# A change to a kernel

A Trainium2 kernel in Tile. Each change is traced through the code before it is run; then its result is given, and at the end why.

## The inputs

From the reference program:

~~~python
D_MODEL = 1024
BATCH = 1
SEQ = 512
DEPTH = 1
SB_HEADS = 8
SB_HEAD_DIM = 64
SB_WIDTH = SB_HEADS * SB_HEAD_DIM
SB_BLOCK = 128
POOL_WINDOWS = (2, 4, 8, 16)
POOL_GROUPS = 4
POOL_GROUP_DIM = 64
POOL_WIDTH = POOL_GROUPS * POOL_GROUP_DIM
GM_GROUPS = 4
GM_GROUP_DIM = 64
GM_WIDTH = GM_GROUPS * GM_GROUP_DIM
GM_CHUNK = 128
N_BRANCH = 3
D_FF = 4 * D_MODEL
RMS_EPS = 1e-6
IN_SIZES = (SB_WIDTH, SB_WIDTH, SB_WIDTH, POOL_WIDTH, GM_WIDTH, GM_WIDTH, N_BRANCH * D_MODEL)
D_IN = sum(IN_SIZES)
IN_SPLITS = tuple(int(s) for s in np.cumsum(IN_SIZES)[:-1])
kernel_name = "hybrid_stickbreak_pool_gmlp_block"
_drawn_inputs = setup_inputs
def setup_inputs(seed: int = 0) -> dict:
    key = jax.random.key(seed)
    ks = jax.random.split(key, 18)
    def nrm(k, shape, scale):
        return jax.random.normal(k, shape, jnp.float32) * scale
    def gain(k, shape):
        return 1.0 + 0.05 * jax.random.normal(k, shape, jnp.float32)
    return {
        "x": nrm(ks[0], (BATCH, SEQ, D_MODEL), 1.0),
        "w_in": nrm(ks[1], (DEPTH, D_MODEL, D_IN), D_MODEL ** -0.5),
        "w_pool": nrm(ks[2], (DEPTH, POOL_GROUPS, POOL_GROUP_DIM, POOL_GROUP_DIM), POOL_GROUP_DIM ** -0.5),
        "pool_scale": gain(ks[3], (DEPTH, POOL_WIDTH)),
        "gm_gain": gain(ks[4], (DEPTH, GM_WIDTH)),
        "w_spatial": nrm(ks[5], (DEPTH, GM_GROUPS, GM_CHUNK, GM_CHUNK), GM_CHUNK ** -0.5),
        "b_spatial": gain(ks[6], (DEPTH, GM_GROUPS, GM_CHUNK)),
        "w_br_sb": nrm(ks[7], (DEPTH, SB_WIDTH, D_MODEL), SB_WIDTH ** -0.5),
        "w_br_pool": nrm(ks[8], (DEPTH, POOL_WIDTH, D_MODEL), POOL_WIDTH ** -0.5),
        "w_br_gm": nrm(ks[9], (DEPTH, GM_WIDTH, D_MODEL), GM_WIDTH ** -0.5),
        "w_out": nrm(ks[10], (DEPTH, D_MODEL, D_MODEL), D_MODEL ** -0.5),
        "g_mix_pre": gain(ks[11], (DEPTH, D_MODEL)),
        "g_mix_post": gain(ks[12], (DEPTH, D_MODEL)),
        "g_ff_pre": gain(ks[13], (DEPTH, D_MODEL)),
        "g_ff_post": gain(ks[14], (DEPTH, D_MODEL)),
        "w_ff_in": nrm(ks[15], (DEPTH, D_MODEL, D_FF), D_MODEL ** -0.5),
        "w_ff_out": nrm(ks[16], (DEPTH, D_FF, D_MODEL), D_FF ** -0.5),
    }
def setup_inputs(seed=0):
    import zlib
    import numpy as np
    out = dict(_drawn_inputs(seed))
    spreads = {}
    factors = {'gm_gain': 4.758, 'b_spatial': 3.078}
    for name, (base, spread) in spreads.items():
        noise = np.random.default_rng([zlib.crc32(name.encode()), seed]).standard_normal(out[name].shape)
        drawn = base * np.exp(spread * noise) if base else spread * noise
        out[name] = __import__('jax').numpy.asarray(drawn.astype(out[name].dtype))
    for name, factor in factors.items():
        out[name] = (out[name] * factor).astype(out[name].dtype)
    return out
~~~

## The kernel

This version passes the check below.

~~~python
from contextlib import ExitStack
from itertools import chain
import concourse.bass as bass
import concourse.tile as tile
from concourse import mybir
from concourse._compat import with_exitstack
from concourse.masks import make_identity
F32 = mybir.dt.float32
F32R = mybir.dt.float32r
BF16 = mybir.dt.bfloat16
I32 = mybir.dt.int32
AF = mybir.ActivationFunctionType
ALU = mybir.AluOpType
PSUM = bass.MemoryType.PSUM
P = 128
T = 512
D = 1024
NT = T // P
KD = D // P
HEADS = 8
DH = 64
FF = 4096
EPS = 1e-6
GELU_C = 0.044715
GELU_S = 1.5957691216057308
C_Q, C_K, C_V, C_P, C_U, C_GV, C_G = 0, 512, 1024, 1536, 1792, 2048, 2304
CHUNK = 1024
AHEAD = 3
ORDERED = True
NO_SYNC = mybir.DependencyInfo(mybir.DependencyClass.NoSync, mybir.DependencyReason.DATA)
RAW, HL = 3, 6
FILLS = (2, 1, 2, 6)
WARM = 13
V_ORDER = [("x", 0), ("w",), (0, 0), ("x", 1), ("w",), (0, 1), (1, 0), (1, 1), ("w",), (0, 2), (1, 2),
           ("x", 2), (2, 0), (2, 1), (2, 2), ("w",), (0, 3), (1, 3), (2, 3), ("x", 3), (3, 0), (3, 1),
           (3, 2), (3, 3)]
@with_exitstack
def trunk_layer(ctx: ExitStack, tc: tile.TileContext, x, w_in, w_pool, pool_scale, gm_gain,
                w_spatial, b_spatial, w_br_sb, w_br_pool, w_br_gm, w_out, g_mix_pre,
                g_mix_post, g_ff_pre, g_ff_post, w_ff_in, w_ff_out, out):
    nc = tc.nc
    x2 = x[0]
    o2 = out[0]
    cst = ctx.enter_context(tc.tile_pool(name="cst", bufs=1))
    wp = ctx.enter_context(tc.tile_pool(name="wp", bufs=1))
    sb = ctx.enter_context(tc.tile_pool(name="sb", bufs=1))
    sm = ctx.enter_context(tc.tile_pool(name="sm", bufs=4))
    RINGS = {"main": 18, "out": 16, "tmp": 12, "nb": 2, "be": 2, "a": 4}
    def slot(ring, name, dt=F32):
        return sb.tile([P, T], dt, name=name, tag=ring, bufs=RINGS[ring])
    last = []
    def pe(op, *args, **kw):
        i = op(*args, **kw).ins
        if ORDERED and last:
            tc.add_manual_dep(i, last[0].name, NO_SYNC, reason="order of the program")
        last[:] = [i]
    w_in_k = w_in[0].rearrange("(k p) n -> p k n", p=P)
    w_out_k = w_out[0].rearrange("(k p) n -> p k n", p=P)
    ff_in_k = w_ff_in[0].rearrange("(k p) n -> p k n", p=P)
    ff_out_k = w_ff_out[0].rearrange("(k p) n -> p k n", p=P)
    br_sb_k = w_br_sb[0].rearrange("(k p) n -> p k n", p=P)
    br_pool_k = w_br_pool[0].rearrange("(k p) n -> p k n", p=P)
    br_gm_k = w_br_gm[0].rearrange("(k p) n -> p k n", p=P)
    plan = []
    def plan_cols(w, c0, n=256):
        first = len(plan)
        for k in range(0, w.shape[1], CHUNK // n):
            plan.append([w[:, k:k + CHUNK // n, c0:c0 + n]])
        return range(first, len(plan))
    use = {}
    use["v"] = plan_cols(w_in_k, C_V, 512)
    def plan_qk(hp):
        for n, w0 in (("q", C_Q), ("k", C_K)):
            plan.append([w_in_k[:, :, w0 + hp * P:w0 + hp * P + P]])
            use[n, hp] = range(len(plan) - 1, len(plan))
    plan_qk(0)
    plan_qk(1)
    use["u"] = plan_cols(w_in_k, C_U)
    plan_qk(2)
    use["gv"] = plan_cols(w_in_k, C_GV)
    plan_qk(3)
    use["p"] = plan_cols(w_in_k, C_P)
    PARTS = 2
    def plan_part(dd):
        for b in (1, 2):
            use["g", b, dd] = plan_cols(w_in_k, C_G + b * D + dd * 256)
        use["br", dd] = range(len(plan), len(plan) + 1)
        plan.append([br_pool_k[:, :, dd * 256:dd * 256 + 256],
                     br_gm_k[:, :, dd * 256:dd * 256 + 256]])
    for dd in range(PARTS):
        plan_part(dd)
    for dd in range(KD // 2):
        if dd >= PARTS:
            plan_part(dd)
        use["g", 0, dd] = plan_cols(w_in_k, C_G + dd * 256)
        use["sb", dd] = range(len(plan), len(plan) + 1)
        plan.append([br_sb_k[:, :, dd * 256:dd * 256 + 256]])
    for hf in range(2):
        use["wo", hf] = plan_cols(w_out_k, hf * 512, 512)
    NB = 4
    FT = FF // P // NB
    for b in range(NB):
        for f in range(0, FT, 2):
            use["f1", b, f] = plan_cols(ff_in_k, (b * FT + f) * P)
        for hf in range(2):
            use["f2", b, hf] = plan_cols(ff_out_k[:, b * FT:(b + 1) * FT, :], hf * 512, 512)
    loaded, made = [], []
    def load_chunk():
        raw = wp.tile([P, CHUNK], F32, name="raw", bufs=RAW)
        at = 0
        for v in plan[len(loaded)]:
            _, a, b = v.shape
            nc.sync.dma_start(raw[:, at:at + a * b].rearrange("p (a b) -> p a b", a=a), v)
            at += a * b
        loaded.append(raw)
    def split_chunk():
        raw = loaded[len(made)]
        hi = wp.tile([P, CHUNK], F32R, name="whi", bufs=HL)
        lo = wp.tile([P, CHUNK], F32R, name="wlo", bufs=HL)
        nc.scalar.copy(hi, raw)
        nc.vector.tensor_sub(lo, raw, hi.bitcast(F32))
        at = 0
        outs = []
        for v in plan[len(made)]:
            _, a, b = v.shape
            outs.append(tuple(t[:, at:at + a * b].rearrange("p (a b) -> p a b", a=a)
                              for t in (hi, lo)))
            at += a * b
        made.append(outs)
        if len(loaded) < len(plan):
            load_chunk()
    class Weights:
        def __init__(self, key, part=0, keep=True):
            self.chunks, self.part, self.keep = use[key], part, keep
            self.tiles = [(i, k) for i in self.chunks
                          for k in range(plan[i][part].shape[1])]
        def __len__(self):
            return len(self.tiles)
        def __getitem__(self, k):
            i, j = self.tiles[k]
            live = self.chunks.start if self.keep else i
            while len(made) < min(len(plan), i + 1 + AHEAD, live + HL):
                split_chunk()
            h, l = made[i][self.part]
            return h[:, j, :], l[:, j, :]
    def split(src, hi, lo, scale=None):
        if scale is None:
            nc.scalar.copy(hi, src)
            nc.vector.tensor_sub(lo, src, hi.bitcast(F32))
        else:
            nc.scalar.activation(hi, src, AF.Copy, scale=scale)
            nc.vector.scalar_tensor_tensor(lo, src, scale, hi.bitcast(F32), ALU.mult,
                                           ALU.subtract)
    def mm3(ps, left, right, first, last):
        (lh, ll), (rh, rl) = left, right
        pe(nc.tensor.matmul, ps, lhsT=lh, rhs=rh, start=first, stop=False)
        pe(nc.tensor.matmul, ps, lhsT=lh, rhs=rl, start=False, stop=False)
        pe(nc.tensor.matmul, ps, lhsT=ll, rhs=rh, start=False, stop=last)
    def cut(pair, s):
        return pair[0][:, s], pair[1][:, s]
    def rstd(ssq, n, name):
        v = sm.tile([P, 1], F32, name=name + "v")
        nc.vector.tensor_scalar(v, ssq, 1.0 / n, EPS, ALU.mult, ALU.add)
        r = sm.tile([P, 1], F32, name=name + "r")
        nc.gpsimd.tensor_tensor(r, v, mhalf, ALU.pow)
        return r
    def rstd2(two, name):
        s = sm.tile([P, 1], F32, name=name + "s")
        nc.vector.tensor_add(s, two[:, 0:1], two[:, 1:2])
        return rstd(s, D, name)
    def square_sum(src, acc):
        nc.scalar.activation(slot("tmp", "junk"), src, AF.Square, accum_out=acc)
    def norm(xt, gain):
        two = sm.tile([P, 2], F32, name="n2")
        for g in range(2):
            square_sum(xt[g], two[:, g:g + 1])
        r = rstd2(two, "n")
        hn = []
        for g in range(2):
            hn.append(slot("tmp", "hn"))
            nc.vector.scalar_tensor_tensor(hn[g], xt[g], r, gain[g], ALU.mult, ALU.mult)
        return hn
    def transpose_to(hn, hT, t, banks):
        for g in range(2):
            pt = banks(g).rearrange("p (j t) -> p j t", j=4)
            for j in range(4):
                pe(nc.tensor.transpose, pt[:, j, :], hn[g][:, j * P:(j + 1) * P], ident)
            ks, ts_ = slice(4 * g, 4 * g + 4), slice(t * P, (t + 1) * P)
            split(pt, hT[0][:, ks, ts_], hT[1][:, ks, ts_])
    def load_x(t, ring):
        xt = [slot(ring, "xt") for _ in range(2)]
        for g in range(2):
            nc.sync.dma_start(xt[g], x2[t * P:(t + 1) * P, g * T:(g + 1) * T])
        return xt
    def bcast_row(src, tiles):
        for g, t in enumerate(tiles):
            n = t.shape[1]
            nc.sync.dma_start(
                t, src[g * n:(g + 1) * n].rearrange("(o n) -> o n", o=1).broadcast_to([P, n]))
        return tiles
    psum = ctx.enter_context(tc.tile_pool(name="psum", bufs=1, space=PSUM))
    def bank(tag, name, dt=F32):
        return psum.tile([P, T], dt, name=name, tag=tag,
                         bufs={"mm": 3, "z": 2, "tr": 2, "av": 1}[tag])
    xts = [load_x(0, "out")]
    grow = [slot("nb", "grow") for _ in range(2)]
    for g in range(2):
        nc.vector.memset(grow[g], 0.0)
        nc.sync.dma_start(grow[g][:1, :], g_mix_pre[:, g * T:(g + 1) * T])
    load_chunk()
    load_chunk()
    xts.append(load_x(1, "out"))
    load_chunk()
    xts.append(load_x(2, "out"))
    xts.append(load_x(3, "out"))
    warm = slot("a", "warm").bitcast(BF16)[:, :T]
    nc.vector.memset(warm, 0.0)
    wps = bank("av", "warm")
    for _ in range(WARM):
        pe(nc.tensor.matmul, wps, lhsT=warm[:, :P], rhs=warm, start=True, stop=True)
    ident = cst.tile([P, P], F32, name="ident")
    make_identity(nc, ident)
    mhalf = cst.tile([P, 1], F32, name="mhalf")
    nc.gpsimd.memset(mhalf, -0.5)
    ones = slot("be", "ones")[:, :P]
    nc.vector.memset(ones, 1.0)
    zeros = cst.tile([P, 1], F32, name="zeros")
    nc.gpsimd.memset(zeros, 0.0)
    def act_pair():
        return tuple(sb.tile([P, KD, T], F32R, name=f"hT{n}", tag=f"hT{n}", bufs=1)
                     for n in range(2))
    if True:
        gpre = [bank("tr", "gpre") for _ in range(2)]
        for g in range(2):
            pe(nc.tensor.matmul, gpre[g], lhsT=ones, rhs=grow[g], start=True, stop=True)
        hT = act_pair()
        def h_at(k, ts_=slice(0, T)):
            return hT[0][:, k, ts_], hT[1][:, k, ts_]
        wv = Weights("v")
        vT = [None] * NT
        psv = [None] * NT
        def v_part(t, c):
            if c == 0:
                psv[t] = bank("mm", "psv")
            for k in range(2 * c, 2 * c + 2):
                mm3(psv[t], h_at(k, slice(t * P, (t + 1) * P)), wv[k], k == 0, k == KD - 1)
            if c == len(use["v"]) - 1:
                vT[t] = [slot("main", "v", F32R).rearrange("p (h a d) -> p h a d", h=4, a=2)
                         for _ in range(2)]
                for g in range(2):
                    split(psv[t][:, g * 256:(g + 1) * 256].rearrange("p (h d) -> p h d", h=4),
                          vT[t][g][:, :, 0, :], vT[t][g][:, :, 1, :])
        def norm_tile(t):
            transpose_to(norm(xts[t], gpre), hT, t, lambda g: bank("z", "trx"))
        for step in V_ORDER:
            if step[0] == "x":
                norm_tile(step[1])
            elif step[0] == "w":
                split_chunk()
            else:
                v_part(*step)
        def proj(wk, c):
            ps = bank("mm", "psc")
            for k in range(KD):
                mm3(ps, cut(wk[k], slice(c, c + P)), h_at(k), k == 0, k == KD - 1)
                yield
            return ps
        oT = [None] * 4
        qk = [None] * 4
        HALF = (slice(0, DH), slice(DH, P))
        def qk_pair(hp):
            up, dn = HALF
            ps = yield from proj(Weights(("q", hp)), 0)
            xq = [slot("main", "xq", F32R) for _ in range(2)]
            ql = slot("tmp", "ql", F32R)
            nc.scalar.copy(xq[0], ps)
            nc.vector.tensor_sub(ql, ps, xq[0].bitcast(F32))
            nc.scalar.copy(xq[1][dn, :], ps[dn, :])
            nc.scalar.copy(xq[0][dn, :], ql[up, :])
            nc.scalar.copy(xq[1][up, :], ql[dn, :])
            ps = yield from proj(Weights(("k", hp)), 0)
            kh = [slot("main", "kh", F32R) for _ in range(2)]
            kl = slot("main", "kl", F32R)
            nc.scalar.copy(kh[0], ps)
            nc.vector.tensor_sub(kl, ps, kh[0].bitcast(F32))
            nc.scalar.copy(kh[1][up, :], ps[dn, :])
            nc.scalar.copy(kh[1][dn, :], ps[dn, :])
            nc.scalar.copy(kh[0][dn, :], ps[up, :])
            qk[hp] = xq, kh, kl
        def stick_scores(hp, i):
            xq, kh, kl = qk[hp]
            n = (i + 1) * P
            tsl = slice(i * P, n)
            zs = [bank("z", "z") for _ in range(2)]
            for j in range(2):
                pe(nc.tensor.matmul, zs[j][:, :n], lhsT=xq[j][:, tsl], rhs=kh[j][:, :n], start=True,
                                 stop=False)
            for j in range(2):
                pe(nc.tensor.matmul, zs[j][:, :n], lhsT=xq[j][HALF[j], tsl], rhs=kl[HALF[j], :n],
                                 start=False, stop=True)
            res = []
            for j in range(2):
                nb, be = slot("nb", "nb"), slot("be", "be")
                nc.scalar.activation(nb[:, :n], zs[j][:, :n], AF.Sigmoid, scale=-0.125)
                nc.scalar.activation(be[:, :n], zs[j][:, :n], AF.Sigmoid, scale=0.125)
                for tile_, fill in ((nb, 1.0), (be, 0.0)):
                    nc.gpsimd.affine_select(tile_[:, n - P:n], tile_[:, n - P:n], [[-1, P]],
                                            ALU.is_ge, fill, base=-1, channel_multiplier=1)
                nc.vector.tensor_tensor_scan(nb[:, :n][:, ::-1], nb[:, :n][:, ::-1],
                                             zeros.broadcast_to([P, n]), 1.0, ALU.mult, ALU.add)
                nc.vector.tensor_mul(be[:, :n - 1], be[:, :n - 1], nb[:, 1:n])
                res.append(be)
            return res
        def stick_transpose(i, be):
            pt = bank("tr", "pt").rearrange("p (s t) -> p s t", s=NT)
            for s in range(i + 1):
                pe(nc.tensor.transpose, pt[:, s, :], be[:, s * P:(s + 1) * P], ident)
            parts = []
            for s0 in range(0, i + 1, 2):
                s1 = min(s0 + 2, i + 1)
                a = slot("a", "a", F32R).rearrange("p (s a t) -> p s a t", s=2, a=2)
                split(pt[:, s0:s1, :], a[:, :s1 - s0, 0, :], a[:, :s1 - s0, 1, :])
                parts.append(a)
            return parts
        def stick_values(hp, i, parts, of):
            av = bank("av", "av").rearrange("p (j a t) -> p j a t", j=2, a=2)
            for j in range(2):
                hd = 2 * hp + j
                for s in range(i + 1):
                    vv = vT[s][hd // 4][:, hd % 4, :, :].rearrange("p a d -> p (a d)")
                    pe(nc.tensor.matmul, av[:, j, :, :], lhsT=vv, rhs=parts[j][s // 2][:, s % 2, :, :],
                                     start=s == 0, stop=s == i)
            low = slot("tmp", "low")[:DH, :2 * P].rearrange("p (j t) -> p j t", j=2)
            nc.scalar.copy(low, av[DH:P, :, 0, :])
            nc.vector.tensor_add(low, av[0:DH, :, 0, :], low)
            for j in range(2):
                nc.vector.tensor_add(of[HALF[j], i * P:(i + 1) * P], av[0:DH, j, 1, :],
                                     low[:, j, :])
        def attention(fill):
            units = [(hp, i) for hp in range(4) for i in range(NT)]
            be = parts = of = None
            for u in range(len(units) + 1):
                if u:
                    hp0, i0 = units[u - 1]
                    parts = []
                    for j in range(2):
                        parts.append(stick_transpose(i0, be[j]))
                        fill(FILLS[j])
                if u < len(units):
                    hp, i = units[u]
                    while qk[hp] is None:
                        fill(1)
                    be = stick_scores(hp, i)
                fill(FILLS[2])
                if u:
                    if i0 == 0:
                        of = slot("tmp", "of")
                    stick_values(hp0, i0, parts, of)
                    if i0 == NT - 1:
                        oT[hp0] = slot("out", "oh", F32R), slot("out", "ol", F32R)
                        split(of, *oT[hp0])
                fill(FILLS[3])
        wsr = slot("tmp", "wsr").rearrange("p (g t) -> p g t", g=4)
        nc.sync.dma_start(wsr, w_spatial[0].rearrange("g t p -> t g p"))
        bsp = cst.tile([P, 2, P], F32, name="bsp")
        for g in range(4):
            nc.sync.dma_start(bsp[(g % 2) * DH:(g % 2) * DH + DH, g // 2, :],
                              b_spatial[0, g:g + 1, :].broadcast_to([DH, P]))
        gmg, = bcast_row(gm_gain[0], [cst.tile([P, 256], F32, name="gmg")])
        wsp = slot("out", "wsh", F32R), slot("out", "wsl", F32R)
        def spatial_weights():
            pw = bank("tr", "pw").rearrange("p (g t) -> p g t", g=4)
            for g in range(4):
                pe(nc.tensor.transpose, pw[:, g, :], wsr[:, g, :], ident)
            wsf = slot("tmp", "wsf")
            nc.scalar.copy(wsf, pw.rearrange("p g t -> p (g t)"))
            nc.gpsimd.affine_select(wsf.rearrange("p (g t) -> p g t", g=4),
                                    wsf.rearrange("p (g t) -> p g t", g=4), [[0, 4], [1, P]],
                                    ALU.is_ge, 0.0, base=0, channel_multiplier=-1)
            split(wsf, *wsp)
        def gelu(dst, ps):
            raw, q = slot("tmp", "ge0"), slot("tmp", "ge1")
            nc.scalar.copy(raw, ps)
            nc.scalar.activation(q, raw, AF.Square, scale=GELU_C ** 0.5)
            nc.vector.scalar_tensor_tensor(q, q, 1.0, raw, ALU.add, ALU.mult)
            nc.scalar.activation(q, q, AF.Sigmoid, scale=GELU_S)
            nc.vector.tensor_mul(dst, q, raw)
        gu = [None] * 2
        gm = [None] * 2
        vn = [None] * 2
        def gating_u():
            wk = Weights("u")
            for a in range(2):
                ps = yield from proj(wk, a * P)
                gu[a] = slot("tmp", "gu")
                gelu(gu[a], ps)
        def gating_v():
            wk = Weights("gv")
            for b in range(2):
                ps = bank("mm", "psgv")
                for c in range(2):
                    t = 2 * b + c
                    for k in range(KD):
                        mm3(ps[:, c * 256:(c + 1) * 256], h_at(k, slice(t * P, (t + 1) * P)),
                            wk[k], k == 0, k == KD - 1)
                        if k % 2:
                            yield
                gv = slot("tmp", "gv")
                gelu(gv, ps)
                for c in range(2):
                    cs = slice(c * 256, (c + 1) * 256)
                    ssq = sm.tile([P, 1], F32, name="gssq")
                    nc.scalar.activation(slot("tmp", "junk")[:, :256], gv[:, cs], AF.Square,
                                         accum_out=ssq)
                    r = rstd(ssq, 256, "g")
                    nc.vector.scalar_tensor_tensor(gv[:, cs], gv[:, cs], r, gmg, ALU.mult,
                                                   ALU.mult)
                vn[b] = slot("out", "vnh", F32R), slot("out", "vnl", F32R)
                split(gv, *vn[b])
        def gating_mix():
            for a in range(2):
                og = slot("tmp", "og")
                for b in range(2):
                    ps = bank("mm", "pmix")
                    for c in range(2):
                        cs = slice(c * 256 + a * P, c * 256 + a * P + P)
                        mm3(ps[:, c * 256:(c + 1) * 256], cut(vn[b], cs),
                            cut(wsp, slice(a * 256, (a + 1) * 256)), True, True)
                    yield
                    pv = ps.rearrange("p (c g t) -> p c g t", c=2, g=2)
                    for j in range(2):
                        rs = slice(j * DH, (j + 1) * DH)
                        nc.vector.tensor_add(
                            og[rs, b * 256:(b + 1) * 256].rearrange("p (c t) -> p c t", c=2),
                            pv[rs, :, j, :], bsp[rs, a:a + 1, :].broadcast_to([DH, 2, P]))
                nc.vector.tensor_mul(og, og, gu[a])
                gm[a] = slot("out", "gmh", F32R), slot("out", "gml", F32R)
                split(og, *gm[a])
        pool = [None] * 2
        wpb = slot("a", "wpb")[:, :2 * P].rearrange("p (a d) -> p a d", a=2)
        wph = cst.tile([P, 2, P], F32R, name="wph")
        wpl = cst.tile([P, 2, P], F32R, name="wpl")
        psc = cst.tile([P, 2], F32, name="psc")
        inv = cst.tile([P, 2, 16], F32, name="inv")
        nc.gpsimd.memset(wpb, 0.0)
        for g in range(4):
            rs = slice((g % 2) * DH, (g % 2) * DH + DH)
            nc.sync.dma_start(wpb[rs, g // 2, rs], w_pool[0, g])
        nc.sync.dma_start(psc, pool_scale[0].rearrange("(a p o) -> p a o", p=P, o=1))
        def pool_constants():
            cnt_i = cst.tile([P, 16], I32, name="cnt_i")
            nc.gpsimd.iota(cnt_i, [[1, 16]], base=1, channel_multiplier=0)
            for g in range(4):
                rs = slice((g % 2) * DH, (g % 2) * DH + DH)
                nc.vector.tensor_scalar(inv[rs, g // 2, :], cnt_i[rs, :], float(2 << g), None,
                                        ALU.min)
            nc.vector.reciprocal(inv, inv)
            split(wpb, wph, wpl)
        pooled_p = [None] * 2
        def pooling():
            wk = Weights("p")
            for a in range(2):
                tok = slot("tmp", "tok")
                ps = yield from proj(wk, a * P)
                nc.scalar.copy(tok, ps)
                def shifted_add(src, step, rows):
                    dst = slot("tmp", "win")
                    nc.vector.tensor_add(dst[rows, step:], src[rows, step:], src[rows, :-step])
                    nc.vector.tensor_copy(dst[rows, :step], src[rows, :step])
                    if rows.start:
                        nc.vector.tensor_copy(dst[:rows.start, :], src[:rows.start, :])
                    return dst
                every, upper = slice(0, P), slice(DH, P)
                cur = tok
                for step, rows in (((1, every), (2, every), (4, every), (8, upper)) if a else
                                   ((1, every), (2, upper))):
                    cur = shifted_add(cur, step, rows)
                pooled = slot("tmp", "pooled")
                for j in range(2):
                    rs = slice(j * DH, (j + 1) * DH)
                    nc.vector.scalar_tensor_tensor(pooled[rs, :], cur[rs, :],
                                                   1.0 / float(2 << (2 * a + j)), tok[rs, :],
                                                   ALU.mult, ALU.subtract)
                first = sm.tile([P, 16], F32, name="first")
                nc.vector.tensor_mul(first, cur[:, :16], inv[:, a, :])
                nc.vector.tensor_sub(pooled[:, :16], first, tok[:, :16])
                pooled_p[a] = slot("tmp", "ph", F32R), slot("tmp", "pl", F32R)
                split(pooled, *pooled_p[a])
        def pool_mix():
            for a in range(2):
                mx = bank("mm", "psm")
                mm3(mx, (wph[:, a, :], wpl[:, a, :]), pooled_p[a], True, True)
                yield
                pool[a] = slot("out", "plh", F32R), slot("out", "pll", F32R)
                split(mx, *pool[a], scale=psc[:, a:a + 1])
        accs = [None] * KD
        mT = [None] * KD
        def gate(b, dd):
            wk = Weights(("g", b, dd))
            res = []
            for e in range(2):
                ps = yield from proj(wk, e * P)
                sg = slot("tmp", "sg")
                nc.scalar.activation(sg, ps, AF.Sigmoid)
                res.append(sg)
            return res
        def branch(w, e, rhs, sg):
            ps = bank("mm", "psb")
            for k in range(len(rhs)):
                mm3(ps, cut(w[k], slice(e * P, (e + 1) * P)), rhs[k], k == 0, k == len(rhs) - 1)
                yield
            nc.vector.tensor_mul(sg, ps, sg)
        def merge_two(dd):
            s1 = yield from gate(1, dd)
            if dd == 0:
                yield from pool_mix()
            s2 = yield from gate(2, dd)
            bp, bg = (Weights(("br", dd), n) for n in range(2))
            for e in range(2):
                yield from branch(bp, e, pool, s1[e])
                yield from branch(bg, e, gm, s2[e])
                nc.vector.tensor_add(s1[e], s1[e], s2[e])
                accs[2 * dd + e] = s1[e]
        def merge_attention(dd):
            s0 = yield from gate(0, dd)
            bs = Weights(("sb", dd))
            for e in range(2):
                d = 2 * dd + e
                yield from branch(bs, e, oT, s0[e])
                nc.vector.tensor_add(s0[e], accs[d], s0[e])
                mT[d] = slot("main", "mh", F32R), slot("main", "ml", F32R)
                split(s0[e], *mT[d])
        def run(work):
            for _ in work:
                pass
        work = chain(qk_pair(1), gating_u(), qk_pair(2), gating_v(), qk_pair(3), gating_mix(), pooling(),
                     *[merge_two(dd) for dd in range(PARTS)])
        def fill(n):
            for _ in range(n):
                next(work, None)
        run(qk_pair(0))
        spatial_weights()
        pool_constants()
        attention(fill)
        run(work)
        for dd in range(KD // 2):
            if dd >= PARTS:
                run(merge_two(dd))
            run(merge_attention(dd))
    x1 = [load_x(t, "out") for t in range(NT)]
    gpost = bcast_row(g_mix_post[0], [slot("nb", "gpost") for _ in range(2)])
    gfpre = bcast_row(g_ff_pre[0], [slot("be", "gfpre") for _ in range(2)])
    gfpost = bcast_row(g_ff_post[0], [slot("a", "gfpost") for _ in range(2)])
    SETS = {"mm": ("mm", "mm", "mm", "av"), "acc": ("z", "z", "tr", "tr")}
    def bank4(which, i, name):
        return bank(SETS[which][i % 4], name)
    def token_gemm(lhs, key, which, done, by_token, between=None):
        wk = Weights(key, keep=by_token)
        n = len(wk)
        ps = [None] * NT
        step = n if by_token else CHUNK // 512
        for k0 in range(0, n, step):
            for t in range(NT):
                if k0 == 0:
                    ps[t] = bank4(which, t, "acc")
                ts_ = slice(t * P, (t + 1) * P)
                for k in range(k0, k0 + step):
                    mm3(ps[t], cut(lhs[k], ts_), wk[k], k == 0, k == n - 1)
                    if between and k == n // 2 - 1:
                        between(t)
                if k0 + step == n:
                    done(t, ps[t])
    h2 = act_pair()
    def finish_token(t, two, yg):
        r = rstd2(two, "p")
        for g in range(2):
            nc.vector.scalar_tensor_tensor(x1[t][g], yg[g], r, x1[t][g], ALU.mult, ALU.add)
    ygs = [[None, None] for _ in range(NT)]
    hns = [None] * NT
    twos = [cst.tile([P, 2], F32, name=f"two{t}") for t in range(NT)]
    def out_done(hf):
        def done(t, ps):
            square_sum(ps, twos[t][:, hf:hf + 1])
            ygs[t][hf] = slot("out", "yg")
            nc.vector.tensor_mul(ygs[t][hf], ps, gpost[hf])
            if hf and t != 2:
                settle(t)
        return done
    def settle(t):
        finish_token(t, twos[t], ygs[t])
        hns[t] = norm(x1[t], gfpre)
    def turn(t):
        transpose_to(hns[t], h2, t, lambda g: bank4("acc", 2 * t + g, "trx"))
    def turn_before(t):
        if t >= 2:
            turn(t - 2)
        if t == 3:
            settle(2)
    token_gemm(mT, ("wo", 0), "acc", out_done(0), False)
    token_gemm(mT, ("wo", 1), "mm", out_done(1), True, turn_before)
    def ff_in(ps, wk, e, ts_):
        for k in range(KD):
            mm3(ps[:, ts_], cut(wk[k], slice(e * P, (e + 1) * P)),
                (h2[0][:, k, ts_], h2[1][:, k, ts_]), k == 0, k == KD - 1)
    def ff_act(ps):
        rl = slot("tmp", "rl")
        nc.scalar.activation(rl, ps, AF.Relu)
        nc.vector.tensor_mul(rl, rl, rl)
        a = slot("main", "ah", F32R), slot("main", "al", F32R)
        split(rl, *a)
        return a
    ys = [[None, None] for _ in range(NT)]
    for b in range(NB):
        aT = []
        first = 0
        if b == 0:
            first = 4
            halves = slice(0, T // 2), slice(T // 2, T)
            wks = [Weights(("f1", b, f)) for f in (0, 2)]
            pss = [bank4("mm", f, "psf") for f in range(first)]
            for f in range(first):
                ff_in(pss[f], wks[f // 2], f % 2, halves[0])
                if f % 2:
                    turn(2 + f // 2)
            for f in range(first):
                ff_in(pss[f], wks[f // 2], f % 2, halves[1])
                aT.append(ff_act(pss[f]))
        for f in range(first, FT):
            if f % 2 == 0:
                wk = Weights(("f1", b, f))
            ps = bank4("mm", f, "psf")
            ff_in(ps, wk, f % 2, slice(0, T))
            aT.append(ff_act(ps))
        def ff_done(hf, b=b):
            def done(t, ps):
                if b == 0:
                    ys[t][hf] = slot("out", "ys")
                    nc.scalar.copy(ys[t][hf], ps)
                else:
                    nc.vector.tensor_add(ys[t][hf], ps, ys[t][hf])
                if b == NB - 1:
                    square_sum(ys[t][hf], twos[t][:, hf:hf + 1])
                    nc.vector.tensor_mul(ys[t][hf], ys[t][hf], gfpost[hf])
                    if hf:
                        finish_token(t, twos[t], ys[t])
                        for g in range(2):
                            nc.sync.dma_start(o2[t * P:(t + 1) * P, g * T:(g + 1) * T], x1[t][g])
            return done
        for hf in range(2):
            token_gemm(aT, ("f2", b, hf), ("acc", "mm")[hf], ff_done(hf), b == NB - 1 and hf == 1)
_INS = ["x", "w_in", "w_pool", "pool_scale", "gm_gain", "w_spatial", "b_spatial", "w_br_sb",
        "w_br_pool", "w_br_gm", "w_out", "g_mix_pre", "g_mix_post", "g_ff_pre", "g_ff_post",
        "w_ff_in", "w_ff_out"]
_OUTS = [((1, 512, 1024), "float32")]
def kernel(**inputs):
    import numpy as _np
    import concourse.bacc as _bacc
    import concourse.tile as _tile
    from concourse import mybir as _mybir
    from concourse.bass_utils import run_bass_kernel_spmd as _run
    nc = _bacc.Bacc("TRN2", target_bir_lowering=False, num_devices=1)
    arrays, args = {}, []
    for name in _INS:
        a = _np.ascontiguousarray(inputs[name])
        arrays[f"in_{name}_dram"] = a
        args.append(nc.dram_tensor(f"in_{name}_dram", a.shape, _mybir.dt.from_np(a.dtype),
                                   kind="ExternalInput").ap())
    for i, (shape, dtype) in enumerate(_OUTS):
        dt = _mybir.dt.from_np(_np.dtype(dtype))
        args.append(nc.dram_tensor(f"out_{i}_dram", shape, dt, kind="ExternalOutput").ap())
    with _tile.TileContext(nc) as tc:
        trunk_layer(tc, *args)
    r = _run(nc, [arrays], core_ids=[0])
    return r.results[0]["out_0_dram"]
~~~

## The check

Each version is built for the chip and then run in the instruction-level simulator with its race detector on. The run must end, and the outputs must be finite and agree with the reference within bounds. A version can fail by a data race, a semaphore race, a deadlock, NaN or inf, wrong values, a read of memory that it has not written, or a refusal by the build. The simulator fills memory that was never written with NaN and refuses most reads of bytes that still belong to an earlier tile. Tile gives a tile its slot at its first write; tiles of one tag take their slots in the order in which the code first writes them, while other ready work may be reordered; a deadlock over slots is found when the kernel is built. The race detector takes semaphore waits and drains, with what follows from them, as order. Queue order serves between TensorE's matmuls and transposes, except in the row-tile case below; on another engine it does not order a compute instruction's write after an earlier compute instruction's read, whatever the distance. It also counts as data races, when nothing orders them, two engines on one PSUM bank and 32-partition quadrant, reads included; two matmuls from different row tiles of one tiling mode into one bank and quadrant; and two Pool instructions in which different Q7 cores both read or both write the same 16 partitions, the cores being counted from each operand's start partition. A wait on an engine's compute instruction covers its earlier compute instructions. Most reads of SBUF or PSUM bytes last written under another tensor's name are refused, padding included.

## Change 1, to the kernel above

~~~diff
--- before.py
+++ after.py
@@ -30,10 +30,13 @@
 NO_SYNC = mybir.DependencyInfo(mybir.DependencyClass.NoSync, mybir.DependencyReason.DATA)
 RAW, HL = 3, 6
 FILLS = (2, 1, 2, 6)
+LEAD = 8
 WARM = 13
-V_ORDER = [("x", 0), ("w",), (0, 0), ("x", 1), ("w",), (0, 1), (1, 0), (1, 1), ("w",), (0, 2), (1, 2),
-           ("x", 2), (2, 0), (2, 1), (2, 2), ("w",), (0, 3), (1, 3), (2, 3), ("x", 3), (3, 0), (3, 1),
-           (3, 2), (3, 3)]
+V_ORDER = [("norm", 0), ("split", 1), ("turn", 0), ("split", 0), ("mm", 0, 0), ("norm", 1),
+           ("split", 1), ("mm", 0, 1), ("turn", 1), ("mm", 0, 2), ("norm", 2), ("mm", 1, 0),
+           ("mm", 1, 1), ("split", 0), ("mm", 1, 2), ("turn", 2), ("mm", 0, 3), ("mm", 1, 3),
+           ("norm", 3), ("mm", 2, 0), ("mm", 2, 1), ("turn", 3), ("mm", 2, 2), ("mm", 2, 3),
+           ("mm", 3, 0), ("mm", 3, 1), ("mm", 3, 2), ("mm", 3, 3)]
 @with_exitstack
 def trunk_layer(ctx: ExitStack, tc: tile.TileContext, x, w_in, w_pool, pool_scale, gm_gain,
                 w_spatial, b_spatial, w_br_sb, w_br_pool, w_br_gm, w_out, g_mix_pre,
@@ -113,12 +116,12 @@
             nc.sync.dma_start(raw[:, at:at + a * b].rearrange("p (a b) -> p a b", a=a), v)
             at += a * b
         loaded.append(raw)
-    def split_chunk():
+    def split_chunk(engine=nc.vector):
         raw = loaded[len(made)]
         hi = wp.tile([P, CHUNK], F32R, name="whi", bufs=HL)
         lo = wp.tile([P, CHUNK], F32R, name="wlo", bufs=HL)
         nc.scalar.copy(hi, raw)
-        nc.vector.tensor_sub(lo, raw, hi.bitcast(F32))
+        engine.tensor_sub(lo, raw, hi.bitcast(F32))
         at = 0
         outs = []
         for v in plan[len(made)]:
@@ -130,8 +133,8 @@
         if len(loaded) < len(plan):
             load_chunk()
     class Weights:
-        def __init__(self, key, part=0, keep=True):
-            self.chunks, self.part, self.keep = use[key], part, keep
+        def __init__(self, key, part=0, keep=True, ahead=AHEAD):
+            self.chunks, self.part, self.keep, self.ahead = use[key], part, keep, ahead
             self.tiles = [(i, k) for i in self.chunks
                           for k in range(plan[i][part].shape[1])]
         def __len__(self):
@@ -139,7 +142,7 @@
         def __getitem__(self, k):
             i, j = self.tiles[k]
             live = self.chunks.start if self.keep else i
-            while len(made) < min(len(plan), i + 1 + AHEAD, live + HL):
+            while len(made) < min(len(plan), i + 1 + self.ahead, live + HL):
                 split_chunk()
             h, l = made[i][self.part]
             return h[:, j, :], l[:, j, :]
@@ -226,6 +229,7 @@
     nc.vector.memset(ones, 1.0)
     zeros = cst.tile([P, 1], F32, name="zeros")
     nc.gpsimd.memset(zeros, 0.0)
+    nc.scalar.activation(sm.tile([P, 1], F32, name="table"), zeros, AF.Sigmoid)
     def act_pair():
         return tuple(sb.tile([P, KD, T], F32R, name=f"hT{n}", tag=f"hT{n}", bufs=1)
                      for n in range(2))
@@ -236,7 +240,7 @@
         hT = act_pair()
         def h_at(k, ts_=slice(0, T)):
             return hT[0][:, k, ts_], hT[1][:, k, ts_]
-        wv = Weights("v")
+        wv = Weights("v", ahead=0)
         vT = [None] * NT
         psv = [None] * NT
         def v_part(t, c):
@@ -250,15 +254,16 @@
                 for g in range(2):
                     split(psv[t][:, g * 256:(g + 1) * 256].rearrange("p (h d) -> p h d", h=4),
                           vT[t][g][:, :, 0, :], vT[t][g][:, :, 1, :])
-        def norm_tile(t):
-            transpose_to(norm(xts[t], gpre), hT, t, lambda g: bank("z", "trx"))
-        for step in V_ORDER:
-            if step[0] == "x":
-                norm_tile(step[1])
-            elif step[0] == "w":
-                split_chunk()
+        hns = {}
+        for what, *of in V_ORDER:
+            if what == "norm":
+                hns[of[0]] = norm(xts[of[0]], gpre)
+            elif what == "turn":
+                transpose_to(hns[of[0]], hT, of[0], lambda g: bank("z", "trx"))
+            elif what == "split":
+                split_chunk(nc.gpsimd if of[0] else nc.vector)
             else:
-                v_part(*step)
+                v_part(*of)
         def proj(wk, c):
             ps = bank("mm", "psc")
             for k in range(KD):
@@ -533,12 +538,14 @@
         def run(work):
             for _ in work:
                 pass
-        work = chain(qk_pair(1), gating_u(), qk_pair(2), gating_v(), qk_pair(3), gating_mix(), pooling(),
+        work = chain(qk_pair(1), gating_u(), qk_pair(2), gating_v(), pooling(), gating_mix(),
+                     qk_pair(3),
                      *[merge_two(dd) for dd in range(PARTS)])
         def fill(n):
             for _ in range(n):
                 next(work, None)
         run(qk_pair(0))
+        fill(LEAD)
         spatial_weights()
         pool_constants()
         attention(fill)
~~~

### Trace

1. Hunks in order.
- `LEAD = 8` is new, and `V_ORDER` is rewritten into norm, turn, split and mm steps.
- `split_chunk(engine=nc.vector)` lets the `lo` subtraction run on GpSimd (tags `raw`, `whi`, `wlo`).
- `Weights` gains `ahead`.
- A Sigmoid writes a new `[P, 1]` `sm` tile "table" from `zeros`.
- `wv` takes `ahead=0`, and the loop splits the old `norm_tile` into `norm` and `transpose_to`.
- The chain puts `pooling()` and `gating_mix()` before `qk_pair(3)`, and `fill(LEAD)` precedes `spatial_weights()`. The `plan` order is unchanged.

2. Weight chunks in the V phase. `use["v"]` is chunks 0 to 3, two k rows each. The splits stand before ("mm",0,0) twice, before ("mm",0,1) once and before ("mm",1,2) once. `made` is 2, 2→3, 3, then 4. `mm (t,c)` reads k=2c and 2c+1, which is chunk c, and needs `made` ≥ c+1. For (0,0) that is 1 against 2; for (0,2), 3 against 3; for (0,3), 4 against 4. No chunk is missing, and `__getitem__` would split one anyway.

3. Does each mm follow its turn? Turn 0 precedes (0,0), turn 1 precedes (1,0), turn 2 precedes (2,0), and turn 3 precedes (3,0). Every norm t precedes turn t. Each row appears with c=0,1,2,3 in order, so start falls on k=0 and stop on k=7. Rows 0, 1 and 2 hold the three "mm" banks. Row 3 opens after (0,3) has emitted its split, which releases row 0's bank. Each psv uses its own bank, so no `start` clears another group's bits.

4. Slots in that phase. `norm(2)` comes after turn 1, and `norm(1)` after turn 0, so two `hn` tiles from one token are pending, plus junk, in 12 tmp slots. The `sm` tags have 4 slots against one live use. The `z` banks alternate over two `trx` tiles, each evacuated by `split`. This closes.

5. GpSimd subtraction. `raw`, `hi.bitcast(F32)` and `lo` are all SBUF, `[128, 1024]`, so the rule of the Trainium skill's PSUM page that GpSimd cannot touch PSUM is met. `raw` is written by DMA and `hi` by ScalarE under the names read here, and both dependencies cross engines and get waits. `lo` is F32R, so its writer rounds it to the matmul's type just as the vector form does; the skill does not list a ban on that output type. All operands start at partition 0, so every Q7 core has the same 16 partitions as in the neighbouring Pool memsets, `affine_select` and pow. Contention with VectorE costs time only.

6. The "table" activation. `zeros` is written by the preceding Pool memset. The output is never read and has its own tag, so no later read depends on it. Its shape `[P, 1]` matches. Later readers of `zeros` are unaffected.

7. Names. `hns` is a dict here and is rebound to a list before `settle` is called. `of` at outer scope is a list; `attention` assigns its own local. `nc` exists when the default argument is evaluated.

8. Weight chunks with the new chain. q0,k0 are 4,5; q1,k1 are 6,7; u is 8,9; q2,k2 are 10,11; gv is 12,13; q3,k3 are 14,15; p is 16,17; gate (1,0) is 18,19. `pooling` at i=17 splits until `made` = min(21, 22) = 21, so chunk 20 is split while chunks 14 and 15 are still unread. With HL=6, tiles 14 to 19 fill the ring. Does chunk 20 steal chunk 14's bytes? No: release depends on all accessors, including the q3 matmuls traced later, so chunk 20's first write is held.

9. Can that hold become a cycle? Chunk 20 waits for a release from 14 to 19. Pooling's matmuls need 16 and 17, whose ring predecessors 10 and 11 were finished by `qk_pair(2)`. `gating_mix` reads no `Weights`, and `qk_pair(3)` reads 14 and 15, already made. Nothing on PE before the q3 matmuls needs chunk 20; its first user is later, in `merge_two`. The held ScalarE copy may be passed by other ready work. The raw load of chunk 23 also just waits. No cycle.

10. Pace of `fill` against the "main" ring of 18. V takes 8 and each pair 5, so pairs 0 and 1 fill it. Calls made before scores of unit u are 8 + 11u. `qk_pair(2)` writes its first `xq` in call 41, and unit 3's scores follow exactly 8+33 = 41 calls. So the `xq` copy waits for a release by scores that stand later on the ordered PE stream. Meanwhile the q bank is held and call 41 opens the k bank, leaving one of three. Unit 3's scores need z banks, freed by unit 2's Sigmoids into `nb` and `be`, with no "main" or "tmp" slot. They run, pair 0 is released, and `xq` proceeds. The held `ql` blocks only tmp tiles written after it, and none feeds those scores.

11. `qk_pair(3)` now begins after 84 calls and writes `xq` in call 93, after unit 7's scores at 85. It completes in call 101, while unit 12's scores follow 140. The `while qk[hp] is None` loop would cover any shortage.

12. The "tmp" ring of 12. `gu` (2) now stays alive through pooling. In the second trip: gu 2, ph/pl of a=0 2, `of` 1, tok, cur and new win 3, giving 8. Later: gu 2, ph/pl 4, `of`, `low`, tok, cur and pooled at most 11. In `gating_mix`: gu 2, ph/pl 4, og, `of`, `low` = 9. In `qk_pair(3)`, ql joins 4. In `merge_two(0)`, s1 2, the four ph/pl, `of` and `low` make 8. It fits.

13. The "out" ring of 16. At mix: wsp 2, vn 4, gm 4, oT at most 4, giving 14. Later gm 4, pool 4 and oT 8 make 16. `vn[1]` is split in call 65, before mix at 81. `inv`, `wph` and `wsp` are written before `attention` starts. `fill(8)` before `spatial_weights` only runs the q1 projection into one mm bank, and its chunks 9 and 10 replace chunks 3 and 4, finished earlier.

14. Weighing. The riskiest access is chunk 20's write while chunk 14 awaits its reader; it closes because the release covers the q3 matmuls and no earlier PE work needs chunk 20. The second is the exact meeting at call 41, closed by the free z banks. What remains is unprinted scheduler behaviour. The forecast is a pass.

Verdict before the run: it passes the check (chance of passing: 85 in 100).

### Result

The version passed the check.

## Why change 1 passed

A near version deadlocked:

~~~text
DeadlockException: Deadlock detected!
Tile xq_1259 (needed by I-1262, InstTensorCopy from kernel.py::281) is waiting for a slot of tag 'main' of pool 'sb' (bufs=18); all of that tag's slots are held by kh_635, kh_636, kh_937, kh_938, kl_637, kl_939, v_288, v_289, v_300, v_301, v_360, v_361, v_391, v_392, xq_591, xq_592, xq_860, xq_861.
Tile pmix_1358 (needed by I-1359, InstMatmult from kernel.py::56) is waiting for a slot of tag 'mm' of pool 'psum' (bufs=3); all of that tag's slots are held by pmix_1349, psc_1213, psc_1267.
[cut]
~~~

From that version to this one:

~~~diff
--- before.py
+++ after.py
@@ -539,5 +539,6 @@
             for _ in work:
                 pass
-        work = chain(qk_pair(1), gating_u(), qk_pair(2), gating_v(), qk_pair(3), gating_mix(), pooling(),
+        work = chain(qk_pair(1), gating_u(), qk_pair(2), gating_v(), pooling(), gating_mix(),
+                     qk_pair(3),
                      *[merge_two(dd) for dd in range(PARTS)])
         def fill(n):
~~~

The deciding place is pair 3's first `slot("main", "xq", F32R)`. V takes 8 of the 18 "main" slots and each pair 5, so pair 3 needs slots that pair 1 holds until unit 7's scores. Scores of unit u follow 8 + 11u fill calls, so unit 7's follow 85.

In the near version `qk_pair(3)` takes calls 65 to 80, so the `xq` copy falls in call 73. It holds the q bank (likely psc_1213), and the k bank (likely psc_1267) opens behind it. The first mix opens pmix_1349 in call 81. Its evacuation writes `og`, a "tmp" tile first written after `ql`, which waits behind `xq`. So pmix_1358 in call 82 finds no "mm" bank. `pe` keeps TensorE in program order, so unit 7's scores stand behind it, and nothing frees pair 1: the message's two waits.

The new chain puts `pooling(), gating_mix(),` before `qk_pair(3)`. It starts in call 85 and writes `xq` in call 93, after unit 7's scores are in the stream. The rules of slot order and first-write order come from the check's text, the counts from the code. The kernel before the change, without `fill(LEAD)`, reached those scores after 77 calls, before any mix bank was asked for.

On a chip. No chip run of this version is shown, and a pass in the simulator leaves that open.

The trace in hindsight. Step 11 decided it: `xq` of pair 3 in call 93, after unit 7's scores at 85. Step 10 counted the analogous meeting of pair 2 correctly: call 41 against scores after 41 calls. Step 14 nevertheless called chunk 20's write the riskiest access and did not name the cycle through `ql`, `og` and the three "mm" banks; the near version's message shows two of its waits, `xq` on "main" and `pmix` on "mm", while the links through `ql` and `og` come from the code.

Step 13 is false in "its chunks 9 and 10 replace chunks 3 and 4". In `fill(8)` only chunk 6 is read, so `made` reaches min(10, 12) = 10 and only chunk 9 is split, replacing 3. Chunk 10 comes in call 9.

The pass settles the open scheduler doubt over chunk 20 and call 41 for this build.

To carry over. When a filler generator is reordered or started earlier under a fixed TensorE order, count the call in which each ring-limited tile is first written against the call count before the instructions that free its slot, and follow which PSUM banks stay held in between.
